# A change to a kernel

A Trainium2 kernel in Tile. Each change is traced through the code before it is run; then its result is given, and at the end why.

## The inputs

From the reference program:

~~~python
D_MODEL = 2048
BATCH = 1
SEQ = 512
DEPTH = 1
D_MIX = D_MODEL
D_RNN = D_MIX // 2
RNN_BLOCKS = 16
RNN_BLOCK = D_RNN // RNN_BLOCKS
CONV_WIDTH = 4
LRU_C = 8.0
MLA_HEADS = 8
QK_NOPE = 128
QK_ROPE = 64
V_HEAD = 128
D_ATT = MLA_HEADS * V_HEAD
Q_LORA = 512
KV_LORA = 512
ROPE_THETA = 10000.0
Q_BLOCK = 128
EPS = 1e-6
IN_SPLITS = (D_RNN, D_RNN, Q_LORA, KV_LORA, QK_ROPE, D_ATT)
D_IN = D_RNN + D_RNN + Q_LORA + KV_LORA + QK_ROPE + D_ATT
ADA_SCALE = 0.5
kernel_name = "hymba_rglru_mla_adaln_layer"
_drawn_inputs = setup_inputs
def setup_inputs(seed: int = 0) -> dict:
    key = jax.random.key(seed)
    ks = jax.random.split(key, 24)
    f32 = jnp.float32
    nrm = lambda k, shape, s: jax.random.normal(k, shape, f32) * s
    gain = lambda k, n: 1.0 + 0.02 * jax.random.normal(k, (DEPTH, n), f32)
    x = jax.random.normal(ks[0], (BATCH, SEQ, D_MODEL), f32)
    c = jax.random.normal(ks[1], (BATCH, D_MODEL), f32)
    offsets = jax.random.randint(ks[2], (BATCH, 1), 0, 1024, dtype=jnp.int32)
    positions = offsets + jnp.arange(SEQ, dtype=jnp.int32)[None, :]
    u = jax.random.uniform(ks[3], (DEPTH, D_RNN), f32, 0.9, 0.999)
    sl = u ** (1.0 / LRU_C)
    lru_lambda = jnp.log(sl) - jnp.log1p(-sl)
    return {
        "x": x,
        "c": c,
        "positions": positions,
        "w_ada": nrm(ks[4], (DEPTH, D_MODEL, 3 * D_MODEL), ADA_SCALE * D_MODEL ** -0.5),
        "b_ada": nrm(ks[5], (DEPTH, 3 * D_MODEL), 0.01),
        "w_in": nrm(ks[6], (DEPTH, D_MODEL, D_IN), D_MODEL ** -0.5),
        "conv_w": nrm(ks[7], (DEPTH, CONV_WIDTH, D_RNN), CONV_WIDTH ** -0.5),
        "conv_b": nrm(ks[8], (DEPTH, D_RNN), 0.01),
        "w_rg_a": nrm(ks[9], (DEPTH, RNN_BLOCKS, RNN_BLOCK, RNN_BLOCK), RNN_BLOCK ** -0.5),
        "b_rg_a": nrm(ks[10], (DEPTH, D_RNN), 0.01),
        "w_rg_x": nrm(ks[11], (DEPTH, RNN_BLOCKS, RNN_BLOCK, RNN_BLOCK), RNN_BLOCK ** -0.5),
        "b_rg_x": nrm(ks[12], (DEPTH, D_RNN), 0.01),
        "lru_lambda": lru_lambda,
        "q_a_norm": gain(ks[13], Q_LORA),
        "w_uq": nrm(ks[14], (DEPTH, Q_LORA, MLA_HEADS * (QK_NOPE + QK_ROPE)), Q_LORA ** -0.5),
        "kv_a_norm": gain(ks[15], KV_LORA),
        "w_ukv": nrm(ks[16], (DEPTH, KV_LORA, MLA_HEADS * (QK_NOPE + V_HEAD)), KV_LORA ** -0.5),
        "q_norm_nope": gain(ks[17], QK_NOPE),
        "q_norm_rope": gain(ks[18], QK_ROPE),
        "k_norm_nope": gain(ks[19], QK_NOPE),
        "k_norm_rope": gain(ks[20], QK_ROPE),
        "w_out": nrm(ks[21], (DEPTH, D_MIX, D_MODEL), D_MIX ** -0.5),
    }
def setup_inputs(seed=0):
    import zlib
    import numpy as np
    out = dict(_drawn_inputs(seed))
    spreads = {}
    factors = {'b_ada': 5.21,
     'conv_b': 8.0,
     'b_rg_a': 200.0,
     'b_rg_x': 64.0,
     'q_a_norm': 8.0,
     'w_uq': 3.6,
     'kv_a_norm': 8.0,
     'q_norm_nope': 8.0,
     'q_norm_rope': 8.0,
     'k_norm_nope': 8.0,
     'k_norm_rope': 8.0}
    for name, (base, spread) in spreads.items():
        noise = np.random.default_rng([zlib.crc32(name.encode()), seed]).standard_normal(out[name].shape)
        drawn = base * np.exp(spread * noise) if base else spread * noise
        out[name] = __import__('jax').numpy.asarray(drawn.astype(out[name].dtype))
    for name, factor in factors.items():
        out[name] = (out[name] * factor).astype(out[name].dtype)
    return out
~~~

## The kernel

This version passes the check below. Parts that the changes do not touch are left out, as marked.

~~~python
import itertools
import math
from contextlib import ExitStack, nullcontext
import numpy as np
import concourse.bass as bass
import concourse.bacc as bacc
import concourse.tile as tile
from concourse import mybir
from concourse.bass_utils import run_bass_kernel_spmd
F32 = mybir.dt.float32
F32R = mybir.dt.float32r
BF16 = mybir.dt.bfloat16
I32 = mybir.dt.int32
AF = mybir.ActivationFunctionType
ALU = mybir.AluOpType
AX = mybir.AxisListType
P = 128
S = 512
D = 2048
NK = D // P
NT = S // P
CHUNKS = ((0, 2), (2, 3), (5, 4), (9, 7))
EPS = 1e-6
MLA_H = 8
WIDE = (3, 2, 2)
NARROW = (3, 3, 3)
NPRE = 1
NPOST = 2
NF = 8
GROUP = (4, 2, 2, 1)
MORDER = tuple(range(8)) + tuple(range(20, 24)) + tuple(range(16, 20)) + tuple(range(8, 16)) + tuple(range(24, 32))
TK = (7, 10, 10, 10, 10)
GSTART = 22
NB0 = 0
NB1 = 1
P0 = 8
XA = 4
SETUP = (1, 2)
NACC = 6
GAHEAD = 5
GRATE = 1.7
BANKS = dict(u=(0, 1), f=(2,), sc=(4, 5), tp=(6,), op=(6,), tq=(7,), oa=(2, 3, 0, 1, 7, 4, 5, 6))
QUOTA = (13, 6, 5, 6, 10)
MAGIC = 12582912.0
C_BADA, C_CW, C_CB, C_BA, C_BX, C_LAM, C_QA, C_KVA, NVEC = 0, 48, 80, 88, 96, 104, 112, 116, 120
R_QN, R_KN, R_QR, R_KR, R_IF, R_ID, R_MK, NROW = 0, 128, 256, 320, 384, 416, 544, 672
TWO_PI = 2.0 * math.pi
def _cut(v, q):
    return round(v / q) * q
P1C = _cut(TWO_PI, 2.0 ** -9)
P2C = _cut(TWO_PI - P1C, 2.0 ** -21)
P3C = TWO_PI - P1C - P2C
def _mod2pi(v):
    return v - round(v / TWO_PI) * TWO_PI
C20, C8 = _mod2pi(2.0 ** 20), _mod2pi(256.0)
C20H, C8H = _cut(C20, 2.0 ** -9), _cut(C8, 2.0 ** -9)
INV_FREQ = np.array([
# ... lines 58 to 66 left out
def body(ctx, nc, tc, a):
    V, G, A, PE, DMA = nc.vector, nc.gpsimd, nc.scalar, nc.tensor, nc.sync
    last_tab = [None]
    def act(out, in_, func, **kw):
        return A.activation(out=out, in_=in_, func=func, **kw)
    def tab(out, in_, func, **kw):
        if last_tab[0] is None:
            i = act(out, in_, func, **kw)
        else:
            with tc.issue_after(last_tab[0]):
                i = act(out, in_, func, **kw)
        last_tab[0] = i.ins if hasattr(i, "ins") else i
        return i
    def stt(out, in0, scalar, in1, op0, op1, **kw):
        return V.scalar_tensor_tensor(out=out, in0=in0, scalar=scalar, in1=in1, op0=op0, op1=op1, **kw)
    mark = [None]
    def behind():
        return tc.issue_after(mark[0]) if mark[0] is not None else nullcontext()
    def ins_of(i):
        return i.ins if hasattr(i, "ins") else i
    def ts(o, i, s1, s2, o0, o1=None):
        if s2 is None:
            return V.tensor_scalar(out=o, in0=i, scalar1=s1, scalar2=None, op0=o0)
        return V.tensor_scalar(out=o, in0=i, scalar1=s1, scalar2=s2, op0=o0, op1=o1)
    def tt(o, x, y, op):
        return V.tensor_tensor(out=o, in0=x, in1=y, op=op)
    def split(hi, lo, src):
        act(hi, src, AF.Copy)
        tt(lo, src, hi.bitcast(F32), ALU.subtract)
    def mm(out, lhsT, rhs, start, stop, **kw):
        PE.matmul(out=out, lhsT=lhsT, rhs=rhs, start=start, stop=stop, **kw)
    def mm3(out, wh, wl, xh, xl, start, stop, **kw):
        mm(out, wh, xh, start, False, **kw)
        mm(out, wh, xl, False, False, **kw)
        mm(out, wl, xh, False, stop, **kw)
    def cols(i):
        return slice(i * P, (i + 1) * P)
    def mm_hi(out, wh, c0, xs, start):
        for i, (xh, xl) in enumerate(xs):
            mm(out, wh[:, cols(c0 + i)], xh, start and i == 0, False)
            mm(out, wh[:, cols(c0 + i)], xl, False, False)
    def mm_lo(out, wl, c0, xs, stop):
        for i, (xh, _) in enumerate(xs):
            mm(out, wl[:, cols(c0 + i)], xh, False, stop and i == len(xs) - 1)
    def mm3s(out, wh, wl, xs, start, stop):
        mm_hi(out, wh, 0, xs, start)
        mm_lo(out, wl, 0, xs, stop)
    def run(gen):
        for _ in gen:
            pass
    ctx.enter_context(tc.manual_schedule(engines={mybir.EngineType.SP}))
    cst = ctx.enter_context(tc.tile_pool(name="cst", bufs=1))
    pj = ctx.enter_context(tc.tile_pool(name="pj", bufs=1))
    big = ctx.enter_context(tc.tile_pool(name="big", bufs=1))
    psp = ctx.enter_context(tc.tile_pool(name="psp", bufs=1, space=bass.MemoryType.PSUM))
    wctx = ExitStack()
    WT = ("wraw", "whi", "wlo")
    wpool = [[wctx.enter_context(tc.tile_pool(name=t, bufs=1)) for t in WT], 2 * S, WIDE]
    p1ctx = ExitStack()
    p1 = p1ctx.enter_context(tc.tile_pool(name="p1", bufs=1))
    cyc = {}
    def banks(**kinds):
        for kind, lst in kinds.items():
            cyc[kind] = itertools.cycle(lst)
    def bank(kind, name):
        return psp.tile([P, S], F32, tag=f"b{next(cyc[kind])}", name=name)
    banks(mm=(0, 1, 2, 3, 4, 5), aux=(6, 7))
    def pjt(n, dt=F32, name=None):
        return pj.tile([P, S], dt, tag=f"pj{n}", name=name or f"pj{n}")
    def bigt(n, name, dt=F32):
        return big.tile([P, 2, S], dt, tag=f"B{n}", name=name)
    raws = itertools.cycle((None, None, None, 16, 17))
    def wtile(tag, name, dt=F32R):
        pools, n, bufs = wpool
        i = WT.index(tag)
        return pools[i].tile([P, n], dt, tag=tag, name=name, bufs=bufs[i])
    def wraw():
        n = next(raws) if wpool[1] > S and extra_raw[0] else None
        return wtile("wraw", "wraw", F32) if n is None else bigt(n, "wraw").rearrange("p k s -> p (k s)")
    extra_raw = [True]
    def wload(src, n):
        raw = wraw()
        DMA.dma_start(out=raw[:, :n], in_=src)
        hi, lo = wtile("whi", "whi"), wtile("wlo", "wlo")
        split(hi[:, :n], lo[:, :n], raw[:, :n])
        return hi, lo
    NB = 18
    vec = cst.tile([P, NVEC], F32, name="vec")
    row = cst.tile([P, NROW], F32, name="row")
    pos_i = p1.tile([P, NT], I32, name="pos_i")
    ident = row[:, R_ID:R_ID + P]
    ident_b = cst.tile([P, P], BF16, name="ident_b")
    mask_b = cst.tile([P, P], BF16, name="mask_b")
    ones = cst.tile([P, P], F32, name="ones")
    mhalf = cst.tile([P, 8], F32, name="mhalf")
    mod = cst.tile([P, 48], F32, name="mod")
    modh = cst.tile([P, 48], F32, name="modh")
    rl = cst.tile([P, 2, 2, NT], F32, name="rl")
    qtab = cst.tile([P, 2, NT, 64], F32, name="qtab")
    ktab = pjt(33, F32, "ktab").rearrange("p (f i c) -> p f i c", f=2, i=NT)
    sp8 = cst.tile([P, 8], F32, name="sp8")
    nsp8 = cst.tile([P, 8], F32, name="nsp8")
    kst_h = cst.tile([P, S], F32R, name="kst_h")
    kst_l = cst.tile([P, S], F32R, name="kst_l")
    crow = bigt(15, "crow")
    crow2 = bigt(14, "crow2")
    for i, t in enumerate((crow, crow2)):
        DMA.dma_start(out=t[0:1], in_=a["c"][:, i * 1024:(i + 1) * 1024])
    V.memset(ones, 1.0)
    G.memset(mhalf, -0.5)
    def rsq(out, ss, scale, n):
        G.tensor_scalar(out=out, in0=ss, scalar1=scale, scalar2=EPS, op0=ALU.mult, op1=ALU.add)
        G.tensor_tensor(out=out, in0=out, in1=mhalf[:, :n], op=ALU.pow)
    cb = p1.tile([P, 4, S], F32, name="cb")
    for q in range(4):
        cb_ps = bank("mm", "cb_ps")
        mm(cb_ps, ones[0:1, :], (crow, crow2)[q // 2][0:1, q % 2], True, True)
        tab(cb[:, q], cb_ps, AF.Silu)
    xt = {}
    xn = [0]
    def xslot(name):
        n = xn[0]
        xn[0] += 1
        return pjt((36, 37, 34, 35)[n % 4], F32, name)
    def xload(k, keep=False):
        xt[k] = pjt(34 + k, F32, f"x{k}") if keep else xslot(f"x{k}")
        DMA.dma_start(out=xt[k], in_=a["x"][k])
    an = [0]
    ttr_last = [None]
    def ttr(t, cv, j, first, last):
        with behind():
            ttr_last[0] = V.tensor_tensor_reduce(
                out=t, in0=t, in1=cv, op0=ALU.mult, op1=ALU.add, scale=1.0,
                scalar=vec[:, C_BADA + j:C_BADA + j + 1] if first else modh[:, j:j + 1],
                accum_out=(mod if last else modh)[:, j:j + 1])
    def ada(j, parts=1):
        t = p1.tile([P, 4, S], F32, tag="ada", name="ada", bufs=3)
        w = 4 // parts
        for n in range(parts):
            c = slice(n * w, (n + 1) * w)
            DMA.dma_start(out=t[:, c], in_=a["ada"][j][:, n * w * S:(n + 1) * w * S].rearrange("p (k s) -> p k s", k=w))
            ttr(t[:, c], cb[:, c], j, n == 0, n == parts - 1)
            yield
    def ada_late(j, cbt, ring):
        for hf in range(2):
            t = bigt(ring[an[0] % len(ring)], "ada")
            an[0] += 1
            DMA.dma_start(out=t, in_=a["ada"][j][:, hf * 1024:(hf + 1) * 1024].rearrange("p (k s) -> p k s", k=2))
            ttr(t, cbt[hf], j, hf == 0, hf == 1)
            yield
    def setup_rope():
        rt = bigt(12, "rt").rearrange("p k s -> p (k s)")
        tmp = lambda nm: rt[:, "abcde".index(nm) * P:("abcde".index(nm) + 1) * P]
        posf = p1.tile([P, NT], F32, tag="posf", name="posf")
        V.tensor_copy(out=posf, in_=pos_i)
        ang, nn, n2, xx, kk = tmp("a"), tmp("b"), tmp("c"), tmp("d"), tmp("e")
        for i in range(NT):
            ts(ang[:, i * 32:(i + 1) * 32], row[:, R_IF:R_IF + 32], posf[:, i:i + 1], None, ALU.mult)
        def rnd(o, i, s):
            ts(o, i, s, MAGIC, ALU.mult, ALU.add)
            ts(o, o, -MAGIC, None, ALU.add)
        def fma(o, i, s, o2):
            stt(o, i, s, o2, ALU.mult, ALU.add)
        rnd(nn, ang, 1.0 / 256.0)
        fma(ang, nn, -256.0, ang)
        rnd(n2, nn, 1.0 / 4096.0)
        fma(nn, n2, -4096.0, nn)
        ts(xx, n2, C20H, None, ALU.mult)
        fma(xx, nn, C8H, xx)
        rnd(kk, xx, 1.0 / TWO_PI)
        for c in (P1C, P2C, P3C):
            fma(xx, kk, -c, xx)
        fma(xx, n2, C20 - C20H, xx)
        fma(xx, nn, C8 - C8H, xx)
        rnd(kk, ang, 1.0 / TWO_PI)
        for c in (P1C, P2C, P3C):
            fma(ang, kk, -c, ang)
        tt(xx, xx, ang, ALU.add)
        rnd(kk, xx, 1.0 / TWO_PI)
        for c in (P1C, P2C, P3C):
            fma(xx, kk, -c, xx)
        ts(xx, xx, 3.1415925, -3.1415925, ALU.min, ALU.max)
        sn, cs = nn, n2
        tab(sn, xx, AF.Sin)
        tab(cs, xx, AF.Sin, scale=0.5)
        tt(cs, cs, cs, ALU.mult)
        ts(cs, cs, -2.0, 1.0, ALU.mult, ALU.add)
        sm = (128 + 64) ** -0.5
        ts(row[:, R_QN:R_QN + P], row[:, R_QN:R_QN + P], sm, None, ALU.mult)
        ts(row[:, R_QR:R_QR + 64], row[:, R_QR:R_QR + 64], sm, None, ALU.mult)
        for t, g0 in ((qtab, R_QR), (ktab, R_KR)):
            for f, sc in enumerate((cs, sn)):
                for hf in range(2):
                    gv = row[:, g0 + 32 * hf:g0 + 32 * hf + 32].rearrange("p (o c) -> p o c", o=1)
                    tt(t[:, f, :, 32 * hf:32 * hf + 32], sc.rearrange("p (i c) -> p i c", i=NT),
                       gv.broadcast_to([P, NT, 32]), ALU.mult)
        V.tensor_copy(out=ident_b, in_=ident)
        V.tensor_copy(out=mask_b, in_=row[:, R_MK:R_MK + P])
    def setup_sp():
        lam = vec[:, C_LAM:C_LAM + 8]
        tmp = lambda nm: p1.tile([P, 8], F32, tag="sp" + nm, name="sp" + nm)
        ab, s, y, y2, acc, rc = (tmp(x) for x in "abcdef")
        act(ab, lam, AF.Abs)
        tab(s, ab, AF.Sigmoid, scale=-1.0)
        ts(rc, s, -1.0, 2.0, ALU.mult, ALU.add)
        V.reciprocal(out=rc, in_=rc)
        tt(y, s, rc, ALU.mult)
        tt(y2, y, y, ALU.mult)
        V.memset(acc, 1.0 / 17.0)
        for kx in range(7, -1, -1):
            tt(acc, acc, y2, ALU.mult)
            ts(acc, acc, 1.0 / (2 * kx + 1), None, ALU.add)
        tt(acc, acc, y, ALU.mult)
        ts(rc, lam, -1.0, 0.0, ALU.mult, ALU.max)
        ts(rc, rc, 8.0, None, ALU.mult)
        stt(sp8, acc, 16.0, rc, ALU.mult, ALU.add)
        ts(nsp8, sp8, -1.0, None, ALU.mult)
    ss8 = p1.tile([P, 8], F32, name="ss8")
    sqj = bigt(13, "sqj").rearrange("p k s -> p (k s)")
    def xsq(i):
        for j in range(2):
            t = bigt(2 + 2 * i + j, "xtok").rearrange("p k s -> p (k s)")
            DMA.dma_start(out=t, in_=a["xtok"][i][:, j * 1024:(j + 1) * 1024])
            act(sqj, t, AF.Square, accum_out=ss8[:, j * 4 + i:j * 4 + i + 1])
            if j == 0:
                for k in range(KT0):
                    PE.transpose(xps[k][:, i * P:(i + 1) * P], t[:, k * P:(k + 1) * P], ident)
    hh, hl = {}, {}
    ada0 = [ada(16, 2), ada(0, 2)]
    KT0 = CHUNKS[0][1]
    DMA.dma_start(out=ident, in_=a["row"][:, R_ID:R_ID + P])
    xps = [bank("aux", "xps") for k in range(KT0)]
    for i in range(NT + 1):
        if i == XA:
            DMA.dma_start(out=vec, in_=a["vec"])
            ts(vec[:, 16:32], vec[:, 16:32], 1.0, None, ALU.add)
            run(ada0[0])
        if i < NT:
            xsq(i)
    for k in range(KT0):
        xt[k] = pjt(34 + k, F32, f"x{k}")
        V.tensor_copy(out=xt[k], in_=xps[k])
    rx = p1.tile([P, NT], F32, name="rx")
    G.tensor_tensor(out=rx, in0=ss8[:, 0:4], in1=ss8[:, 4:8], op=ALU.add)
    rsq(rx, rx, 1.0 / D, NT)
    rb_ps = bank("aux", "rb_ps")
    for i in range(NT):
        mm(rb_ps[:, i * P:(i + 1) * P], rx[:, i:i + 1].broadcast_to([P, P]), ident, True, True)
    rb = p1.tile([P, S], F32, tag="rb", name="rb")
    act(rb, rb_ps, AF.Copy)
    def make_h(k):
        if k >= CHUNKS[0][1]:
            xload(k)
            G.tensor_tensor(out=xt[k], in0=xt[k], in1=rb, op=ALU.mult)
        parts = 2 if k < KT0 else 1
        if k:
            yield from ada(16 + k, parts)
        yield from ada0[1] if k == 0 else ada(k, parts)
        x = xt[k]
        t = bigt(k, f"h{k}", F32R)
        hh[k], hl[k] = t[:, 0], t[:, 1]
        if k < CHUNKS[0][1]:
            stt(x, x, mod[:, 16 + k:17 + k], rb, ALU.mult, ALU.mult)
            ts(hh[k], x, mod[:, k:k + 1], None, ALU.add)
            i = stt(hl[k], x, mod[:, k:k + 1], hh[k].bitcast(F32), ALU.add, ALU.subtract)
            mark[0] = ins_of(i)
        else:
            act(hh[k], x, AF.Identity, scale=mod[:, 16 + k:17 + k], bias=mod[:, k:k + 1])
            act(x, x, AF.Identity, scale=mod[:, 16 + k:17 + k], bias=mod[:, k:k + 1])
            tt(hl[k], x, hh[k].bitcast(F32), ALU.subtract)
    run(make_h(0))
    NG = NF // 4
    wfs = {(k, n): bigt(6 + k * NG + n, "wfs", F32R) for k in range(KT0) for n in range(NG)}
    wfraw = {kn: pjt(16 + i, F32, "wfraw") for i, kn in enumerate(wfs)}
    def wf_load(k, n):
        raw = wfraw[k, n]
        DMA.dma_start(out=raw, in_=a["winf"][k, n])
        act(wfs[k, n][:, 0], raw, AF.Copy)
    def wf_lo(k, n):
        tt(wfs[k, n][:, 1], wfraw[k, n], wfs[k, n][:, 0].bitcast(F32), ALU.subtract)
    for n in range(NG):
        wf_load(0, n)
    los = iter(range(NG))
    for i, _ in enumerate(make_h(1)):
        if i >= NB0:
            with tc.issue_after(ins_of(ttr_last[0])):
                for n in itertools.islice(los, NB1):
                    wf_lo(0, n)
    for n in los:
        with behind():
            wf_lo(0, n)
    for n in range(NG):
        wf_load(1, n)
        with behind():
            wf_lo(1, n)
    DMA.dma_start(out=row[:, :R_ID], in_=a["row"][:, :R_ID])
    DMA.dma_start(out=row[:, R_MK:], in_=a["row"][:, R_MK:])
    DMA.dma_start(out=pos_i, in_=a["pos"])
    XR, GR, QC, KVC, GA, KR = 0, 8, 16, 20, 24, 32
    slot = {m: pjt(m) for m in range(33)}
    NCH = len(CHUNKS)
    def evac(ci, m, ps):
        if ci == 0:
            act(slot[m], ps, AF.Copy)
        else:
            tt(slot[m], ps, slot[m], ALU.add)
    def hs(ci):
        k0, kc = CHUNKS[ci]
        return [(hh[k], hl[k]) for k in range(k0, k0 + kc)]
    def proj_group(ci, g):
        kc, G = CHUNKS[ci][1], GROUP[ci]
        ms = MORDER[g * G:(g + 1) * G]
        wh, wl = wload(a[f"win{ci}"][g], G * kc * P)
        ps = [bank("mm", "pp") for _ in ms]
        for i in range(G):
            mm_hi(ps[i], wh, i * kc, hs(ci), True)
        for i, m in enumerate(ms):
            mm_lo(ps[i], wl, i * kc, hs(ci), True)
            evac(ci, m, ps[i])
    def proj_last(n, kind, parts):
        ps = bank(kind, "pp")
        kc = CHUNKS[LC][1]
        for k0, k1 in parts:
            wh, wl = wload(a[f"win{LC}"][n, :, k0 * P:k1 * P], (k1 - k0) * P)
            mm3s(ps, wh, wl, hs(LC)[k0:k1], k0 == 0, k1 == kc)
            if k1 == kc:
                evac(LC, MORDER[n], ps)
            yield
    def proj_first(ms):
        k0, kc = CHUNKS[0]
        ps = [bank("mm" if n < 6 else "aux", "pp") for n, m in enumerate(ms)]
        for k in range(k0, k0 + kc):
            for i, (w, h) in enumerate(((0, hh), (0, hl), (1, hh))):
                for n, m in enumerate(ms):
                    mm(ps[n], wfs[k, n // 4][:, w, (n % 4) * P:(n % 4 + 1) * P], h[k], k == k0 and i == 0, k == k0 + kc - 1 and i == 2)
        for n, m in enumerate(ms):
            evac(0, m, ps[n])
    def proj_kr(ci):
        k0, kc = CHUNKS[ci]
        ps = bank("mm", "pk")
        raw = wraw()
        DMA.dma_start(out=raw[:, :kc * 64], in_=a[f"wkr{ci}"])
        hl_ = wtile("whi", "wkhl")
        w3 = hl_[:, :kc * P].rearrange("p (k h c) -> p k h c", k=kc, h=2)
        r3 = raw[:, :kc * 64].rearrange("p (k c) -> p k c", k=kc)
        act(w3[:, :, 0], r3, AF.Copy)
        tt(w3[:, :, 1], r3, w3[:, :, 0].bitcast(F32), ALU.subtract)
        for i, (h, l) in enumerate(hs(ci)):
            mm(ps, hl_[:, cols(i)], h, i == 0, False)
            mm(ps, hl_[:, cols(i)], l, False, i == kc - 1)
        evac(ci, KR, ps)
    LC = NCH - 1
    for ci in range(LC):
        nk0, nkc = CHUNKS[ci + 1]
        hgen = itertools.chain.from_iterable(make_h(k) for k in range(nk0, nk0 + nkc))
        done = 0
        ng = 32 // GROUP[ci]
        g0 = NF // GROUP[ci] if ci == 0 else 0
        if ci == 0:
            proj_first(MORDER[:NF])
        for g in range(g0, ng):
            while done < 2 * nkc * (g + 1 - g0) // (ng - 1 - g0):
                next(hgen, None)
                done += 1
            if g == (g0 + ng) // 2:
                proj_kr(ci)
            proj_group(ci, g)
            if ci == SETUP[0] and g == SETUP[1]:
                with behind():
                    setup_rope()
            if ci == SETUP[0] and g == SETUP[1] + 3:
                setup_sp()
        run(hgen)
    p1ctx.close()
    extra_raw[0] = False
    rgctx = ExitStack()
    rg = rgctx.enter_context(tc.tile_pool(name="rg", bufs=1))
    LK0 = CHUNKS[-1][0]
    FREE = list(range(LK0)) + list(range(16, NB))
    kvt = [bigt(FREE[i], f"kvt{i}", F32R) for i in range(5)]
    XC = [FREE[5 + i] for i in range(4)]
    AL = [FREE[9 + i] for i in range(2)]
    xcn, aln = [0], [0]
    def half(tags, cnt, cache, name):
        n = cnt[0]
        cnt[0] += 1
        if n % 2 == 0:
            cache[0] = bigt(tags[(n // 2) % len(tags)], name)
        return cache[0][:, n % 2]
    xcc, alc = [None], [None]
    def tmp(name):
        return rg.tile([P, S], F32, tag="t", name=name, bufs=4)
    def rg_conv(m):
        w = lambda t: vec[:, C_CW + 8 * t + m:C_CW + 8 * t + m + 1]
        x = slot[XR + m]
        xc = half(XC, xcn, xcc, "xc")
        act(xc, x, AF.Identity, scale=w(3), bias=vec[:, C_CB + m:C_CB + m + 1])
        for s in (1, 2, 3):
            stt(xc[:, s:S], x[:, 0:S - s], w(3 - s), xc[:, s:S], ALU.mult, ALU.add)
        xs = rg.tile([P, 2, S], F32R, tag="xs", name="xs", bufs=2)
        xh, xl = xs[:, 0], xs[:, 1]
        split(xh, xl, xc)
        raw = rg.tile([P, 256], F32, tag="graw", name="graw", bufs=2)
        DMA.dma_start(out=raw, in_=a["wrg"][m])
        gh = rg.tile([P, 256], F32R, tag="gh", name="gh", bufs=2)
        gl = rg.tile([P, 256], F32R, tag="gl", name="gl", bufs=2)
# ... lines 473 to 477 left out
        tab(x, pr, AF.Sigmoid, bias=vec[:, C_BA + m:C_BA + m + 1])
        ig = tmp("ig")
        tab(ig, pi, AF.Sigmoid, bias=vec[:, C_BX + m:C_BX + m + 1])
        tt(xc, ig, xc, ALU.mult)
        return xc
    def rg_decay(m):
        r = slot[XR + m]
        al = half(AL, aln, alc, "al")
        tab(al, r, AF.Exp, scale=nsp8[:, m:m + 1])
        tab(r, r, AF.Tanh, scale=sp8[:, m:m + 1])
        a2 = tmp("a2")
        act(a2, al, AF.Square)
        stt(r, a2, 1.0, r, ALU.add, ALU.mult)
        return al
    def rg_scan(m, xc, al):
        r = slot[XR + m]
        tab(r, r, AF.Sqrt)
        tt(xc, r, xc, ALU.mult)
        V.tensor_tensor_scan(out=r, data0=al, data1=xc, initial=0.0, op0=ALU.mult, op1=ALU.add)
    def lat_stat(sq0, j, src):
        if j == 0:
            act(sq0, src, AF.Square)
            return
        sq = tmp("lsq")
        act(sq, src, AF.Square)
        tt(sq0, sq0, sq, ALU.add)
        if j == 3:
            ps = bank("aux", "lps")
            for i in range(NT):
                mm(ps[:, i:i + 1], sq0[:, i * P:(i + 1) * P], ones[:, 0:1], True, True)
            return ps
    def lat_fin(ps, which):
        ss = cst.tile([P, NT], F32, name=f"ls{which}")
        V.tensor_copy(out=ss, in_=ps[:, 0:NT])
        rsq(rl[:, which, 0, :], ss, 1.0 / 512.0, NT)
        tt(rl[:, which, 1, :], rl[:, which, 0, :], rl[:, which, 0, :], ALU.mult)
    def lat_split(hi, lo, src, gcol):
        act(hi, src, AF.Copy, scale=vec[:, gcol:gcol + 1])
        stt(lo, src, vec[:, gcol:gcol + 1], hi.bitcast(F32), ALU.mult, ALU.subtract)
# ... lines 517 to 521 left out
    def latent(m, base, which, hi, lo, gcol, cache=[None]):
        j = m - base
        if j == 0:
            cache[0] = rg.tile([P, S], F32, tag="lacc", name="lacc")
        lps = lat_stat(cache[0], j, slot[m])
        if j:
            hi[j] = pjt(m - 1, F32R, f"lat{m}")
        lat_split(hi[j], lo[j], slot[m], gcol + j)
        if j == 3:
            lat_fin(lps, which)
    def do_kr():
        tp = bank("aux", "krt")
        for i in range(NT):
            PE.transpose(tp[:, i * P:(i + 1) * P], slot[KR][:, i * P:(i + 1) * P], ident)
        t4 = tmp("kr4")
        act(t4, tp, AF.Copy)
        v4 = t4.rearrange("p (i h c) -> p i h c", i=NT, h=2)
        k_ = tmp("k_")
        k3 = k_[:, 0:256].rearrange("p (i c) -> p i c", i=NT)
        tt(k3, v4[:, :, 0], v4[:, :, 1], ALU.add)
        q3 = k_[:, 256:512].rearrange("p (i c) -> p i c", i=NT)
        act(q3, k3, AF.Square)
        sk = cst.tile([P, NT], F32, name="sk")
        V.tensor_reduce(out=sk, in_=q3, axis=AX.X, op=ALU.add)
        rsq(sk, sk, 1.0 / 64.0, NT)
        tt(k3, k3, sk.rearrange("p (i o) -> p i o", o=1).broadcast_to([P, NT, 64]), ALU.mult)
        ab = tmp("kab")
        A_ = ab[:, 0:256].rearrange("p (i c) -> p i c", i=NT)
        B_ = ab[:, 256:512].rearrange("p (i c) -> p i c", i=NT)
        tt(A_, k3, ktab[:, 0], ALU.mult)
        tt(B_, k3, ktab[:, 1], ALU.mult)
        tt(k3[:, :, 0:32], A_[:, :, 0:32], B_[:, :, 32:64], ALU.subtract)
        tt(k3[:, :, 32:64], B_[:, :, 0:32], A_[:, :, 32:64], ALU.add)
        eh = rg.tile([P, NT, 64], F32R, tag="eh", name="eh")
        act(eh, k3, AF.Copy)
        for dst in (kst_h, kst_l):
            tp = bank("aux", "ktp")
            e = tmp("ke").rearrange("p (i d c) -> p i d c", i=NT, d=2)
            for d in range(2):
                if dst is kst_h:
                    V.tensor_copy(out=e[:, :, d], in_=eh.bitcast(F32))
                else:
                    tt(e[:, :, d], k3, eh.bitcast(F32), ALU.subtract)
            for i in range(NT):
                PE.transpose(tp[:, i * P:(i + 1) * P], e[:, i].rearrange("p d c -> p (d c)"), ident)
            act(dst, tp, AF.Copy)
    yh, yl = {}, {}
    def fin_gr(m):
        yt = tmp("yt")
        tt(yt, slot[XR + m], slot[GR + m], ALU.mult)
        yh[m] = pjt(XR + m, F32R, f"yh{m}")
        yl[m] = pjt(GR + m, F32R, f"yl{m}")
        split(yh[m], yl[m], yt)
    banks(mm=(0, 1, 2, 3), aux=(4, 5, 6, 7))
    xcs, als = {}, {}
    for n, m in enumerate(MORDER[:24]):
        run(proj_last(n, "mm", ((0, 7),)))
        if n == 16:
            proj_kr(LC)
            do_kr()
        if n in (19, 23):
            for m in range(n - 19, n - 15):
                tab(slot[GR + m], slot[GR + m], AF.Silu)
            for m in range(n - 19, n - 15):
                fin_gr(m)
        if n in (4, 5):
            for t in (2 * n - 8, 2 * n - 7):
# ... lines 589 to 610 left out
    wpool[:] = [[ctx.enter_context(tc.tile_pool(name=t + "n", bufs=1)) for t in WT], S, NARROW]
    p3ctx = ExitStack()
    p3 = p3ctx.enter_context(tc.tile_pool(name="p3", bufs=1))
    HT = FREE[5:]
    banks(**BANKS)
    KT, QT = HT[0:3], HT[3:6]
    grp = {}
    def produce(g):
# ... lines 619 to 621 left out
        qp = [p3.tile([P, S], F32R, tag=f"qp{(2 * g + d) % 3}", name="qp") for d in range(2)]
# ... lines 623 to 638 left out
        def nope(pb, which, grow, dst):
            kt = [p3.tile([P, S], F32, tag="kt", name="kt", bufs=2) for _ in range(2)]
            s = p3.tile([P, 2, 4], F32, tag="hs", name="hs", bufs=2)
            for u in range(2):
                act(kt[u], pb[u], AF.Copy)
            for u in range(2):
                for q in range(4):
                    jk = p3.tile([P, P], BF16, tag="jk", name="jk")
# ... lines 647 to 668 left out
        def val(pb):
            for i in range(NT):
                for d in range(2):
                    c0 = (i % 2) * 256 + d * P
                    act(vt4[d][:, i], pb[i // 2][:, c0:c0 + P], AF.Copy, scale=rl[:, 0, 0, i:i + 1])
            yield
        def qpe():
# ... lines 676 to 680 left out
            qs = p3.tile([P, S], F32, tag="qa", name="qs")
# ... lines 682 to 686 left out
            o = p3.tile([P, S], F32, tag="qb", name="qo")
            act(o, tp, AF.Square)
            s = p3.tile([P, 8], F32, tag="hs8", name="hs8")
# ... lines 690 to 698 left out
            B_ = p3.tile([P, S], F32, tag="qa", name="qB")
# ... lines 700 to 706 left out
            oh = p3.tile([P, NT, 2, 64], F32R, tag="oh", name="oh", bufs=1)
            act(oh, o4, AF.Copy)
            yield
            for h in range(2):
                e = p3.tile([P, NT, 2, 64], F32, tag="qa", name="qe")
# ... lines 712 to 732 left out
    def attend(g):
        kT, qT, qp, vt4 = grp[g]
        for hd in range(2):
            h = 2 * g + hd
            PT = p3.tile([P, NT, S], F32, tag="PT", name="PT")
            def block(i):
# ... lines 739 to 747 left out
                nm = p3.tile([P, 1], F32, tag="nm", name="nm", bufs=4)
                sm = p3.tile([P, 1], F32, tag="sm", name="sm", bufs=4)
                V.tensor_reduce(out=nm, in_=sp[:, :n], axis=AX.X, op=ALU.max, negate=True)
                pr = p3.tile([P, S], F32, tag="pr", name="pr", bufs=2)
# ... lines 752 to 761 left out
            def pv():
# ... lines 763 to 766 left out
                yt = p3.tile([P, S], F32, tag="yt", name="yt")
# ... lines 768 to 771 left out
                (tab if h == MLA_H - 1 else act)(yh[8 + h], yt, AF.Copy)
                tt(yl[8 + h], yt, yh[8 + h].bitcast(F32), ALU.subtract)
                yield
            for i in range(NT):
                b = block(i)
                next(b)
                pipe.append(b)
                yield
            p = pv()
            next(p)
            pipe.append(p)
            yield
    YS = [QC + 3, KVC + 3, KR, 33, 34, KVC, KVC + 1, KVC + 2]
    ops = {}
    HV = [slice(0, S // 2), slice(S // 2, S)]
    def oproj(m, k0, k1, first, last, kind="oa"):
        halves = m == order[-1]
        if first:
            if halves:
                for i in range(2):
                    ops[m, i] = bank(kind, "oa")
            else:
                ops[m] = bank(kind, "oa")
        wh, wl = wload(a["wout"][m][:, k0 * P:k1 * P], (k1 - k0) * P)
        xs = [(yh[k], yl[k]) for k in range(k0, k1)]
        if halves:
            for i, t in enumerate(HV):
                mm3s(ops[m, i][:, t], wh, wl, [(xh[:, t], xl[:, t]) for xh, xl in xs], first, last)
        else:
            mm3s(ops[m], wh, wl, xs, first, last)
    cb2, acc = [], {}
    AT = list(range(LK0, 16))
    def load_c():
        for i in range(2):
            t = bigt(AT[5 + i], f"cbo{i}")
            DMA.dma_start(out=t, in_=a["c"].broadcast_to([P, D])[:, i * 1024:(i + 1) * 1024]
                          .rearrange("p (k s) -> p k s", k=2))
            cb2.append(t)
    silued, half, half3 = set(), set(), set()
    ring = AT[NACC // 2:5]
    order = list(range(NACC, NACC + 4)) + list(range(NACC)) + list(range(NACC + 4, 16))
    agen = itertools.chain.from_iterable(ada_late(32 + m, cb2, ring) for m in order)
    nada = [0]
    def gates(n):
        while nada[0] < min(32, n):
            next(agen)
            nada[0] += 1
    def paced():
        st = 0
        for n, _ in enumerate(fillers()):
            if cb2 and len(half) >= 0 and n >= GSTART:
                st += 1
                gates(int(st * GRATE))
            yield
    def fillers():
        for n, m in enumerate(MORDER[24:]):
            steps = proj_last(24 + n, "f", ((0, 4), (4, 7)))
            next(steps)
            yield
            next(steps)
            if n == 7:
                for mm_ in MORDER[24:]:
                    tab(slot[mm_], slot[mm_], AF.Silu)
                    silued.add(mm_)
            yield
        at = None
# ... lines 838 to 872 left out
    def advance():
        for g_ in list(pipe):
            try:
                next(g_)
            except StopIteration:
                pipe.remove(g_)
    fill = paced()
    done = [0]
    def ticks(prod, att, n, quota):
# ... lines 882 to 886 left out
        for s in range(n):
            advance()
            want = -(-7 * (s + 1) // n) if prod is not None else 0
            while pc < want:
                next(prod, None)
                pc += 1
            if att is not None:
                next(att, None)
            while done[0] < f0 + quota * (s + 1) // n:
                next(fill, None)
                done[0] += 1
    ticks(produce(0), None, TK[0], QUOTA[0])
    for g in range(4):
        ticks(produce(g + 1) if g < 3 else None, attend(g), TK[g + 1], QUOTA[g + 1])
    while pipe:
        advance()
        next(fill, None)
    run(fill)
    p3ctx.close()
    gates(32)
    XRT = FREE[0:5] + [HT[i] for i in (0, 1, 3)]
    xo = {}
    def oload(mp):
        xo[mp] = bigt(XRT[mp], "xo")
        for d in range(2):
            DMA.dma_start(out=xo[mp][:, d], in_=a["x"][2 * mp + d])
    def ofin(m, ps):
        r = xo[m // 2][:, m % 2]
        for i, t in enumerate(HV if m == order[-1] else [slice(0, S)]):
            stt(r[:, t], (ps if m != order[-1] else ops[m, i])[:, t], mod[:, 32 + m:33 + m], r[:, t], ALU.mult, ALU.add)
            A.dma_start(out=a["out"][m][:, t], in_=r[:, t])
    for n in range(GAHEAD):
        oload(order[2 * n] // 2)
    for m in order[4 + NPRE:4 + NPRE + NPOST]:
        oproj(m, 8, 12, True, False)
        half.add(m)
    for n, m in enumerate(order):
        ks = [(15, 16)] if m in half3 else [(12, 16)] if m in half else [(8, 12), (12, 16)]
        if m not in acc and m not in half:
            ks = [(0, 4), (4, 8)] + ks
        for k0, k1 in ks:
            oproj(m, k0, k1, k0 == 0 or (m in acc and k0 == 8), k1 == 16)
        if n % 2 == 0 and n // 2 + GAHEAD < 8:
            oload(order[2 * (n // 2 + GAHEAD)] // 2)
        if m in acc:
            tt(acc[m], ops[m], acc[m], ALU.add)
            ofin(m, acc[m])
        else:
            ofin(m, ops.get(m))
def _layout(x, c, positions, w_ada, b_ada, w_in, conv_w, conv_b, w_rg_a, b_rg_a, w_rg_x, b_rg_x, lru_lambda,
            q_a_norm, w_uq, kv_a_norm, w_ukv, q_norm_nope, q_norm_rope, k_norm_nope, k_norm_rope, w_out):
    f = np.float32
    con = np.ascontiguousarray
    d = {}
    d["x"] = con(x[0].T).reshape(NK, P, S)
    d["xtok"] = con(x[0]).reshape(NT, P, D)
    d["c"] = con(c).reshape(1, D)
    d["pos"] = con(positions[0].reshape(NT, P).T)
    d["ada"] = con(w_ada[0].T).reshape(48, P, D)
    w = w_in[0]
    cols = np.concatenate([w[:, 0:2048], w[:, 2048:2560], w[:, 2560:3072], w[:, 3136:4160]], axis=1)
    c4 = cols.reshape(NK, P, 32, P)
    c4 = c4[:, :, list(MORDER)]
    for ci, (k0, kc) in enumerate(CHUNKS):
        G = GROUP[ci]
        t = c4[k0:k0 + kc].reshape(kc, P, 32 // G, G, P)
        d[f"win{ci}"] = con(t.transpose(2, 1, 3, 0, 4)).reshape(32 // G, P, G * kc * P)
    kc = CHUNKS[0][1]
    d["winf"] = con(c4[:kc, :, :NF].reshape(kc, P, NF // 4, 4 * P).transpose(0, 2, 1, 3))
    kr4 = w[:, 3072:3136].reshape(NK, P, 64)
    for ci, (k0, kc) in enumerate(CHUNKS):
        d[f"wkr{ci}"] = con(kr4[k0:k0 + kc].transpose(1, 0, 2)).reshape(P, kc * 64)
    g = np.zeros((8, P, 2, P), f)
    for m in range(8):
        for gi, wr in enumerate((w_rg_a[0], w_rg_x[0])):
            for b in range(2):
                g[m, b * 64:(b + 1) * 64, gi, b * 64:(b + 1) * 64] = wr[2 * m + b]
    d["wrg"] = g.reshape(8, P, 256)
    uk = w_ukv[0].reshape(2, 2, P, 4, 2, 2, P)
    t = uk.transpose(3, 0, 2, 1, 5, 4, 6)
    d["wuk"] = con(t[:, :, :, :, 0].transpose(0, 2, 1, 3, 4, 5)).reshape(4, P, 1024)
    d["wuv"] = con(t[:, :, :, :, 1].transpose(0, 2, 1, 3, 4, 5)).reshape(4, P, 1024)
    uq = w_uq[0].reshape(2, 2, P, 4, 2, 192).transpose(3, 0, 2, 1, 4, 5)
    d["wqn"] = con(uq[..., 0:128].transpose(0, 2, 1, 3, 4, 5)).reshape(4, P, 1024)
    uq2 = w_uq[0].reshape(4, P, 4, 2, 192).transpose(2, 1, 0, 3, 4)
    d["wqp"] = con(uq2[..., 128:192]).reshape(4, P, 512)
    d["wout"] = con(w_out[0].reshape(16, P, 16, P).transpose(2, 1, 0, 3)).reshape(16, P, 2048)
    v = np.zeros((P, NVEC), f)
    v[:, 0:48] = b_ada[0].reshape(48, P).T
    v[:, C_CW:C_CW + 32] = conv_w[0].reshape(4, 8, P).transpose(2, 0, 1).reshape(P, 32)
    for col, arr in ((C_CB, conv_b), (C_BA, b_rg_a), (C_BX, b_rg_x), (C_LAM, lru_lambda)):
        v[:, col:col + 8] = arr[0].reshape(8, P).T
# ... lines 979 to 989 left out
def kernel(**inputs):
    arrays = _layout(**{k: np.asarray(v) for k, v in inputs.items()})
    nc = bacc.Bacc("TRN2", target_bir_lowering=False, num_devices=1, dynamic_dma_scratch_size=1024)
    a = {k: nc.dram_tensor("in_" + k, v.shape, mybir.dt.from_np(v.dtype), kind="ExternalInput").ap()
         for k, v in arrays.items()}
    a["out"] = nc.dram_tensor("out", (16, P, S), F32, kind="ExternalOutput").ap()
    with tile.TileContext(nc, schedule_with_timeline_sim=True) as tc:
        with ExitStack() as ctx:
            body(ctx, nc, tc, a)
    r = run_bass_kernel_spmd(nc, [{"in_" + k: v for k, v in arrays.items()}], core_ids=[0])
    o = np.asarray(r.results[0]["out"]).reshape(D, S)
    return np.ascontiguousarray(o.T).reshape(1, S, D)
~~~

## The check

Each version is built for the chip and then run in the instruction-level simulator with its race detector on. The run must end, and the outputs must be finite and agree with the reference within bounds. A version can fail by a data race, a semaphore race, a deadlock, NaN or inf, wrong values, a read of memory that it has not written, or a refusal by the build. The simulator fills memory that was never written with NaN and refuses most reads of bytes that still belong to an earlier tile. Tile gives a tile its slot at its first write; tiles of one tag take their slots in the order in which the code first writes them, while other ready work may be reordered; a deadlock over slots is found when the kernel is built.

## Change 1, to the kernel above

~~~diff
--- before.py
+++ after.py
@@ -34,8 +34,9 @@
 NB0 = 0
 NB1 = 1
 P0 = 8
-XA = 4
-SETUP = (1, 2)
+XA = (8, 8)
+SQ0 = (0, 5, 10, 15)
+SETUP = (0, 2)
 NACC = 6
 GAHEAD = 5
 GRATE = 1.7
@@ -153,7 +154,7 @@
     NB = 18
     vec = cst.tile([P, NVEC], F32, name="vec")
     row = cst.tile([P, NROW], F32, name="row")
-    pos_i = p1.tile([P, NT], I32, name="pos_i")
+    pos_i = cst.tile([P, NT], I32, name="pos_i")
     ident = row[:, R_ID:R_ID + P]
     ident_b = cst.tile([P, P], BF16, name="ident_b")
     mask_b = cst.tile([P, P], BF16, name="mask_b")
@@ -168,29 +169,31 @@
     nsp8 = cst.tile([P, 8], F32, name="nsp8")
     kst_h = cst.tile([P, S], F32R, name="kst_h")
     kst_l = cst.tile([P, S], F32R, name="kst_l")
-    crow = bigt(15, "crow")
-    crow2 = bigt(14, "crow2")
-    for i, t in enumerate((crow, crow2)):
-        DMA.dma_start(out=t[0:1], in_=a["c"][:, i * 1024:(i + 1) * 1024])
+    c4 = pjt(20, F32, "c4")[0:4]
+    DMA.dma_start(out=c4, in_=a["c"])
+    id4 = p1.tile([4, 4], F32, name="id4")
+    DMA.dma_start(out=id4, in_=a["row"][0:4, R_ID:R_ID + 4])
     V.memset(ones, 1.0)
-    G.memset(mhalf, -0.5)
+    V.memset(mhalf, -0.5)
     def rsq(out, ss, scale, n):
         G.tensor_scalar(out=out, in0=ss, scalar1=scale, scalar2=EPS, op0=ALU.mult, op1=ALU.add)
         G.tensor_tensor(out=out, in0=out, in1=mhalf[:, :n], op=ALU.pow)
     cb = p1.tile([P, 4, S], F32, name="cb")
+    ch, cl = (pjt(21 + i, F32R, f"c4{n}")[0:4] for i, n in enumerate("hl"))
+    sel = pjt(23, F32R, "sel")[0:4].rearrange("p (q o) -> p q o", q=4)
+    V.tensor_copy(out=sel, in_=id4.rearrange("p (q o) -> p q o", o=1).broadcast_to([4, 4, P]))
+    tab(c4, c4, AF.Silu)
+    split(ch, cl, c4)
+    cps = [bank("mm", "cb_ps") for _ in range(4)]
+    for r in (ch, cl):
+        for q in range(4):
+            mm(cps[q], sel[:, q], r, r is ch, r is cl)
     for q in range(4):
-        cb_ps = bank("mm", "cb_ps")
-        mm(cb_ps, ones[0:1, :], (crow, crow2)[q // 2][0:1, q % 2], True, True)
-        tab(cb[:, q], cb_ps, AF.Silu)
+        if q % 2:
+            act(cb[:, q], cps[q], AF.Copy)
+        else:
+            V.tensor_copy(out=cb[:, q], in_=cps[q])
     xt = {}
-    xn = [0]
-    def xslot(name):
-        n = xn[0]
-        xn[0] += 1
-        return pjt((36, 37, 34, 35)[n % 4], F32, name)
-    def xload(k, keep=False):
-        xt[k] = pjt(34 + k, F32, f"x{k}") if keep else xslot(f"x{k}")
-        DMA.dma_start(out=xt[k], in_=a["x"][k])
     an = [0]
     ttr_last = [None]
     def ttr(t, cv, j, first, last):
@@ -215,9 +218,9 @@
             ttr(t, cbt[hf], j, hf == 0, hf == 1)
             yield
     def setup_rope():
-        rt = bigt(12, "rt").rearrange("p k s -> p (k s)")
-        tmp = lambda nm: rt[:, "abcde".index(nm) * P:("abcde".index(nm) + 1) * P]
-        posf = p1.tile([P, NT], F32, tag="posf", name="posf")
+        rt = [pjt(34 + i, F32, f"rt{i}") for i in range(2)]
+        tmp = lambda nm: rt["abcde".index(nm) // 4][:, cols("abcde".index(nm) % 4)]
+        posf = cst.tile([P, NT], F32, name="posf")
         V.tensor_copy(out=posf, in_=pos_i)
         ang, nn, n2, xx, kk = tmp("a"), tmp("b"), tmp("c"), tmp("d"), tmp("e")
         for i in range(NT):
@@ -264,7 +267,7 @@
         V.tensor_copy(out=mask_b, in_=row[:, R_MK:R_MK + P])
     def setup_sp():
         lam = vec[:, C_LAM:C_LAM + 8]
-        tmp = lambda nm: p1.tile([P, 8], F32, tag="sp" + nm, name="sp" + nm)
+        tmp = lambda nm: cst.tile([P, 8], F32, name="sp" + nm)
         ab, s, y, y2, acc, rc = (tmp(x) for x in "abcdef")
         act(ab, lam, AF.Abs)
         tab(s, ab, AF.Sigmoid, scale=-1.0)
@@ -281,43 +284,57 @@
         ts(rc, rc, 8.0, None, ALU.mult)
         stt(sp8, acc, 16.0, rc, ALU.mult, ALU.add)
         ts(nsp8, sp8, -1.0, None, ALU.mult)
-    ss8 = p1.tile([P, 8], F32, name="ss8")
-    sqj = bigt(13, "sqj").rearrange("p k s -> p (k s)")
-    def xsq(i):
-        for j in range(2):
-            t = bigt(2 + 2 * i + j, "xtok").rearrange("p k s -> p (k s)")
-            DMA.dma_start(out=t, in_=a["xtok"][i][:, j * 1024:(j + 1) * 1024])
-            act(sqj, t, AF.Square, accum_out=ss8[:, j * 4 + i:j * 4 + i + 1])
-            if j == 0:
-                for k in range(KT0):
-                    PE.transpose(xps[k][:, i * P:(i + 1) * P], t[:, k * P:(k + 1) * P], ident)
     hh, hl = {}, {}
+    KT0 = CHUNKS[0][1]
     ada0 = [ada(16, 2), ada(0, 2)]
-    KT0 = CHUNKS[0][1]
+    ss_ps = bank("aux", "ss_ps")
+    def xload(i):
+        if i in (0, 7):
+            for d in range(2):
+                xt[2 * i + d] = pjt((34, 36)[i // 7] + d, F32, f"x{2 * i + d}")
+                DMA.dma_start(out=xt[2 * i + d], in_=a["xp"][i][:, d * S:(d + 1) * S])
+        else:
+            t = bigt(8 + i, "xp")
+            DMA.dma_start(out=t, in_=a["xp"][i].rearrange("p (d s) -> p d s", d=2))
+            xt[2 * i], xt[2 * i + 1] = t[:, 0], t[:, 1]
+    sums = [None]
+    def xsq(k):
+        sq = pjt(28 + SQ0.index(k) if k in SQ0 else 24 + k % 4, F32, "sq")
+        act(sq, xt[k], AF.Square)
+        if k in SQ0:
+            sums[0] = sq
+        else:
+            tt(sums[0], sums[0], sq, ALU.add)
+        if k + 1 in SQ0 or k == NK - 1:
+            for i in range(NT):
+                mm(ss_ps[:, i:i + 1], sums[0][:, cols(i)], ones[:, 0:1], k < SQ0[1] and i == 0, k == NK - 1,
+                   skip_group_check=True)
     DMA.dma_start(out=ident, in_=a["row"][:, R_ID:R_ID + P])
-    xps = [bank("aux", "xps") for k in range(KT0)]
-    for i in range(NT + 1):
-        if i == XA:
-            DMA.dma_start(out=vec, in_=a["vec"])
-            ts(vec[:, 16:32], vec[:, 16:32], 1.0, None, ALU.add)
+    DMA.dma_start(out=vec, in_=a["vec"])
+    ts(vec[:, 16:32], vec[:, 16:32], 1.0, None, ALU.add)
+    tab(sel[:, 0, 0:1], ones[0:4, 0:1], AF.Sqrt)
+    for i in range(NK // 2 + 1):
+        if i == XA[0]:
             run(ada0[0])
-        if i < NT:
-            xsq(i)
-    for k in range(KT0):
-        xt[k] = pjt(34 + k, F32, f"x{k}")
-        V.tensor_copy(out=xt[k], in_=xps[k])
-    rx = p1.tile([P, NT], F32, name="rx")
-    G.tensor_tensor(out=rx, in0=ss8[:, 0:4], in1=ss8[:, 4:8], op=ALU.add)
-    rsq(rx, rx, 1.0 / D, NT)
+        if i == XA[1]:
+            next(ada0[1])
+        if i < NK // 2:
+            xload(i)
+            for d in range(2):
+                xsq(2 * i + d)
+    vx, yx, tx, rx = (p1.tile([P, NT], F32, name=n) for n in ("vx", "yx", "tx", "rx"))
+    ts(vx, ss_ps[:, 0:NT], 1.0 / D, EPS, ALU.mult, ALU.add)
+    V.reciprocal(out=tx, in_=vx)
+    tab(yx, tx, AF.Sqrt)
+    tt(tx, yx, yx, ALU.mult)
+    stt(tx, tx, -0.5, vx, ALU.mult, ALU.mult)
+    stt(rx, tx, 1.5, yx, ALU.add, ALU.mult)
     rb_ps = bank("aux", "rb_ps")
     for i in range(NT):
-        mm(rb_ps[:, i * P:(i + 1) * P], rx[:, i:i + 1].broadcast_to([P, P]), ident, True, True)
+        mm(rb_ps[:, cols(i)], rx[:, i:i + 1].broadcast_to([P, P]), ident, True, True)
     rb = p1.tile([P, S], F32, tag="rb", name="rb")
     act(rb, rb_ps, AF.Copy)
     def make_h(k):
-        if k >= CHUNKS[0][1]:
-            xload(k)
-            G.tensor_tensor(out=xt[k], in0=xt[k], in1=rb, op=ALU.mult)
         parts = 2 if k < KT0 else 1
         if k:
             yield from ada(16 + k, parts)
@@ -325,18 +342,17 @@
         x = xt[k]
         t = bigt(k, f"h{k}", F32R)
         hh[k], hl[k] = t[:, 0], t[:, 1]
-        if k < CHUNKS[0][1]:
-            stt(x, x, mod[:, 16 + k:17 + k], rb, ALU.mult, ALU.mult)
+        stt(x, x, mod[:, 16 + k:17 + k], rb_ps if k < 1 else rb, ALU.mult, ALU.mult)
+        if k < KT0:
             ts(hh[k], x, mod[:, k:k + 1], None, ALU.add)
-            i = stt(hl[k], x, mod[:, k:k + 1], hh[k].bitcast(F32), ALU.add, ALU.subtract)
+        else:
+            act(hh[k], x, AF.Identity, bias=mod[:, k:k + 1])
+        i = stt(hl[k], x, mod[:, k:k + 1], hh[k].bitcast(F32), ALU.add, ALU.subtract)
+        if k < KT0:
             mark[0] = ins_of(i)
-        else:
-            act(hh[k], x, AF.Identity, scale=mod[:, 16 + k:17 + k], bias=mod[:, k:k + 1])
-            act(x, x, AF.Identity, scale=mod[:, 16 + k:17 + k], bias=mod[:, k:k + 1])
-            tt(hl[k], x, hh[k].bitcast(F32), ALU.subtract)
     run(make_h(0))
     NG = NF // 4
-    wfs = {(k, n): bigt(6 + k * NG + n, "wfs", F32R) for k in range(KT0) for n in range(NG)}
+    wfs = {(k, n): bigt(4 + k * NG + n, "wfs", F32R) for k in range(KT0) for n in range(NG)}
     wfraw = {kn: pjt(16 + i, F32, "wfraw") for i, kn in enumerate(wfs)}
     def wf_load(k, n):
         raw = wfraw[k, n]
@@ -431,11 +447,6 @@
             if g == (g0 + ng) // 2:
                 proj_kr(ci)
             proj_group(ci, g)
-            if ci == SETUP[0] and g == SETUP[1]:
-                with behind():
-                    setup_rope()
-            if ci == SETUP[0] and g == SETUP[1] + 3:
-                setup_sp()
         run(hgen)
     p1ctx.close()
     extra_raw[0] = False
@@ -576,6 +587,10 @@
     xcs, als = {}, {}
     for n, m in enumerate(MORDER[:24]):
         run(proj_last(n, "mm", ((0, 7),)))
+        if n == SETUP[0]:
+            setup_rope()
+        if n == SETUP[1]:
+            setup_sp()
         if n == 16:
             proj_kr(LC)
             do_kr()
@@ -804,8 +819,7 @@
     def load_c():
         for i in range(2):
             t = bigt(AT[5 + i], f"cbo{i}")
-            DMA.dma_start(out=t, in_=a["c"].broadcast_to([P, D])[:, i * 1024:(i + 1) * 1024]
-                          .rearrange("p (k s) -> p k s", k=2))
+            DMA.dma_start(out=t, in_=a["c"][2 * i:2 * i + 2].rearrange("(o k) s -> o k s", o=1).broadcast_to([P, 2, S]))
             cb2.append(t)
     silued, half, half3 = set(), set(), set()
     ring = AT[NACC // 2:5]
@@ -908,8 +922,7 @@
     xo = {}
     def oload(mp):
         xo[mp] = bigt(XRT[mp], "xo")
-        for d in range(2):
-            DMA.dma_start(out=xo[mp][:, d], in_=a["x"][2 * mp + d])
+        DMA.dma_start(out=xo[mp], in_=a["xp"][mp].rearrange("p (d s) -> p d s", d=2))
     def ofin(m, ps):
         r = xo[m // 2][:, m % 2]
         for i, t in enumerate(HV if m == order[-1] else [slice(0, S)]):
@@ -938,9 +951,8 @@
     f = np.float32
     con = np.ascontiguousarray
     d = {}
-    d["x"] = con(x[0].T).reshape(NK, P, S)
-    d["xtok"] = con(x[0]).reshape(NT, P, D)
-    d["c"] = con(c).reshape(1, D)
+    d["xp"] = con(x[0].T.reshape(8, 2, P, S).transpose(0, 2, 1, 3)).reshape(8, P, 2 * S)
+    d["c"] = con(c).reshape(4, S)
     d["pos"] = con(positions[0].reshape(NT, P).T)
     d["ada"] = con(w_ada[0].T).reshape(48, P, D)
     w = w_in[0]
~~~

### Trace

1. The hunks, in order.
 - Constants: `XA = (8, 8)`, `SQ0 = (0, 5, 10, 15)`, `SETUP = (0, 2)`.
 - `pos_i` moves from p1 to cst.
 - `crow`/`crow2` (B15, B14) give way to `c4`, `ch`, `cl`, `sel` in pj20 to pj23 and `id4` in p1. The memset of `mhalf` moves to VectorE. `cb` is evacuated from four mm banks.
 - The old `xslot` and `xload` go. Rope scratch moves from B12 to pj34/35, and `posf` and the `sp*` tiles move to cst.
 - Token-major statistics are replaced by `xp` loads, squares in pj24 to pj31, `ss_ps`, and a Newton step for `rx`.
 - `make_h` is rewritten, and `wfs` moves to B4..B7.
 - The setup calls move into the 24-step loop. `load_c`, `oload` and `_layout` follow the new arrays.

2. Conditioning row. `d["c"]` is (4, 512), so `c4` row q holds c[512q..512q+511], which the old crow pair supplied to `cb[:, q]`. `sel[c, q, o] = id4[c, q]`, and id4 is the corner of the ident columns of `row`. Hence `mm(cps[q], sel[:, q], r, r is ch, r is cl)` has lhsT [4,128] and rhs [4,512], and yields row q on all partitions. For each q the `ch` product starts and the `cl` product adds. Silu is applied before the split, and hi plus lo restores the value. Banks 0..3 each hold one 512-column fp32 output. The result matches the old `cb`.

3. Does the later `tab(sel[:, 0, 0:1], ones[0:4, 0:1], AF.Sqrt)` damage anything? It writes `sel` after the eight matmuls in program order, so Tile orders it as a write after reads. Nothing reads `sel` afterwards. `ones` is filled by the earlier memset.

4. Loads of x. i=0 gives pj34, pj35 for x0, x1. i=1 gives B9 for x2, x3. i=6 gives B14 for x12, x13. i=7 gives pj36, pj37 for x14, x15. `_layout` transposes (8,2,P,S) to (8,P,2,S), so half d of row block i is feature block 2i+d. This also serves `oload`.

5. Could h tiles meet x tiles in the same B tag? h_(8+i) takes B(8+i), whose x blocks are 2i and 2i+1. For i=1, h9 follows the uses of x3. For i=6, h14 follows x13. Since 2i+1 < 8+i for i ≤ 6, each x pair is finished first. h14 and h15 read pj36/37, not their own slots. No cycle forms.

6. `wfs` takes B4..B7. h4 takes B4 next, during ci=0, but `proj_first(MORDER[:NF])` stands before that loop and is the last reader. h5..h7 come in ci=1. The x tags begin at B9, so they do not overlap wfs.

7. Squares. k=0 writes pj28; k=1..4 use pj25, 26, 27, 24 and are added. At k=4, `k + 1 in SQ0` sends four matmuls. The next groups end at k=9, k=14 and k=15, with sums in pj29, pj30, pj31. Every k is counted once, and `cols(i)` puts token block i into column i.

8. Is the single start flag sound? Start holds only for k=4, i=0. The Trainium skill page on PSUM says that `first_mm` clears the bits of the whole bank over the written quadrants, and that a matmul without it overwrites where the bit is clear and adds where it is set. So columns 1..3 overwrite at k=4 and all four add at k=9, 14, 15. This needs the i=0 matmul first on PE. All of them write one bank of one tile and become ready in code order. Tile's bank-level tracking leaves two TensorE instructions in queue order. `ts(vx, ss_ps[:, 0:NT], ...)` reads only the four written columns.

9. The norm. tx = 1/v, yx = sqrt(tx), then tx = -0.5·yx²·v, and rx = (tx+1.5)·yx: the Newton step for v^(-1/2). `G` is no longer needed here. All operands start at partition 0.

10. `rb_ps` is read by `act(rb, rb_ps, AF.Copy)` and, for k=0, by the `stt` with `rb_ps` as in1. Two engines read one bank; can they collide? The skill's PSUM page counts read against read as a collision. Tile's bank tracker serialises a same-bank pair of two engines within one tensor, which closes it. VectorE has only that one tensor from PSUM, since x is in SBUF. Aux banks run ss=6, rb=7, then proj_first's last two groups reuse 6 and 7 after the reads.

11. make_h. x becomes x·(1+scale)·rb in place, and vec columns 16..31 get their +1 before any `ttr`. hh is x+shift, and hl is (x+shift)-hh. The second `act` that formerly rewrote x is gone, and hl adds the shift itself. At i=8 `run(ada0[0])` and `next(ada0[1])` issue; `make_h(0)` takes the remaining half through `yield from ada0[1]`, writing `mod[:, 0]`.

12. Moved setup. rope runs at n=0, after `p1ctx.close()`. It uses row, pos_i, posf, qtab (cst), ktab (pj33) and pj34/35, last held by x0 and x1; none is in p1. "abcd" fall in rt0 and "e" in rt1 columns 0..127. First printed reader of ktab is `do_kr` at n=16. sp8/nsp8 are written at n=2, placed before the printed `n in (4, 5)` branch. The calls of `rg_decay` are in left-out lines, so their n is not shown. The `tab` chain stays in code order.

13. Names without tags: `cst.tile([P, 8], F32, name="sp" + nm)` and the p1 generator for vx, yx, tx, rx. Would one shared slot deadlock them? Each carries a distinct explicit name. Nothing printed shows several such tiles sharing a slot, so separate slots are the reading; it remains a builder detail.

14. Space in the first phase, per partition: cst about 10,880, pj 38×2048 = 77,824, big 18×4096 = 73,728, weights 7×4096 = 28,672, p1 cb 8,192 + ada 24,576 + rb 2,048. The sum is 225,920. The small p1 tiles drop from ten to five while cst gains eight: a net of three tiles, 96 bytes at 32-byte padding. With about 512 bytes of small tiles the total is near 226,432, against 229,376 less the 1,024 scratch = 228,352. It fits. Later phases grow by 256 bytes of cst; their sums are partly left out.

15. `load_c`: `a["c"][2 * i:2 * i + 2]` becomes [1,2,512] broadcast to [P,2,S], the same data as before. No printed line still reads `a["x"]` or `a["xtok"]`.

16. Weighing: no certain fault emerged. The riskiest access is the four-column accumulation in `ss_ps`, closed by `k < SQ0[1] and i == 0` starting the bank exactly once. Residual doubt lies in the tag default and tight space. The forecast is a pass.

Verdict before the run: it passes the check (chance of passing: 81 in 100).

### Result

The version passed the check.

## Why change 1 passed

A near version deadlocked:

~~~text
DeadlockException: Deadlock detected!
Tile sq_154 (needed by I-155, InstActivation from kernel.py::72) is waiting for a slot of tag 'pj24' of pool 'pj' (bufs=1); all of that tag's slots are held by sq_139.
Tile sq_173 (needed by I-174, InstActivation from kernel.py::72) is waiting for a slot of tag 'pj25' of pool 'pj' (bufs=1); all of that tag's slots are held by sq_158.
Tile sq_199 (needed by I-200, InstActivation from kernel.py::72) is waiting for a slot of tag 'pj26' of pool 'pj' (bufs=1); all of that tag's slots are held by sq_179.
[cut]
~~~

From that version to this one (the hunks that bear on the fault; 4 others are left out):

~~~diff
--- before.py
+++ after.py
@@ -300,5 +300,5 @@
     sums = [None]
     def xsq(k):
-        sq = pjt(24 + k % 4, F32, "sq")
+        sq = pjt(28 + SQ0.index(k) if k in SQ0 else 24 + k % 4, F32, "sq")
         act(sq, xt[k], AF.Square)
         if k in SQ0:
~~~

The place that broke in the near version is the choice of square tags in `xsq`. `sums[0]` is an accumulator: the tile written at k=0, 5 or 10 is still read and rewritten by `tt(sums[0], sums[0], sq, ALU.add)` through k=4, 9 and 14, then read by the matmuls.

The near version used `24 + k % 4` for every k. k=0 and k=4 both map to pj24, 5 and 9 to pj25, 10 and 14 to pj26. With one slot per tag, the later square waits for the accumulator's slot, while the accumulator is released only after an add that needs that square. The message shows these three tags: sq_154 waits on sq_139, sq_173 on sq_158, sq_199 on sq_179. It gives tile ids, not k, so the pairs (0,4), (5,9), (10,14) are likely, though with `SQ0 = (0, 5, 10, 15)` the tag arithmetic fits no other reading.

The passing line `pjt(28 + SQ0.index(k) if k in SQ0 else 24 + k % 4, F32, "sq")` puts accumulators in pj28 to pj31. Tags 24 to 27 then hold only squares that end at their add. The rule is `bufs=1` per tag, from the code and the message. The build found the deadlock, so no program reached the simulator.

On a chip. No chip run of this version is shown, and a pass in the simulator leaves that open.

The trace in hindsight. Step 7 decided it, listing pj28 for k=0 and pj24 for k=4, with later sums in pj29, pj30, pj31. It used this only to show that every k is counted once; it never asked whether an accumulator and its last square share a slot, and step 16 named the `ss_ps` start flag as the riskiest access instead. So the deciding line was read but its purpose was missed. Step 13 rested on a guess about default tags; the build's success settles that the cst and p1 tiles given a name but no tag cause no slot deadlock. The pass also settles that the first phase fits (step 14) and that the single start flag gives right values in the simulator. Step 12 left the `rg_decay` calls open because they are in left-out lines; the pass settles that order too.

To carry over. When temporaries rotate through single-slot tags and one of them becomes a running sum, check that no temporary added into that sum maps to the sum's own tag.
